# A change to a kernel

A Trainium2 kernel in raw Bass. Each change is traced through the code before it is run; then its result is given, and at the end why.

## The inputs

From the reference program:

~~~python
D_MODEL = 2048
BATCH = 1
SEQ = 256
DEPTH = 1
CHUNK = 64
HEAD_DIM = 128
SWA_Q_HEADS = 8
SWA_KV_HEADS = 2
WINDOW = 128
WINDOW_CHUNKS = WINDOW // CHUNK
SB_HEADS = 8
SB_BLOCK = 128
DN_HEADS = 8
DN_CONV = 4
SWA_Q_W = SWA_Q_HEADS * HEAD_DIM
SWA_KV_W = SWA_KV_HEADS * HEAD_DIM
SB_W = SB_HEADS * HEAD_DIM
DN_W = DN_HEADS * HEAD_DIM
IN_WIDTHS = (SWA_Q_W, SWA_KV_W, SWA_KV_W,
             SB_W, SB_W, SB_W,
             3 * DN_W, DN_HEADS, DN_HEADS, DN_W,
             D_MODEL, D_MODEL, D_MODEL)
N_IN = sum(IN_WIDTHS)
N_GROUPS = 4
EXPERTS_PER_GROUP = 8
N_EXPERTS = N_GROUPS * EXPERTS_PER_GROUP
TOP_K = 2
D_EXPERT = 512
MOE_BLOCK = 128
PLE_DIM = 256
kernel_name = "hybrid_swa_stickbreak_gdn_hiermoe"
~~~

The reference program's inputs, by name, type and shape:

~~~text
x: float32 [1, 256, 2048]
p: float32 [1, 1, 256, 256]
mix_norm: float32 [1, 2048]
w_in: float32 [1, 2048, 14864]
swa_q_norm: float32 [1, 128]
swa_k_norm: float32 [1, 128]
swa_sinks: float32 [1, 8]
sb_q_norm: float32 [1, 128]
sb_k_norm: float32 [1, 128]
dn_conv: float32 [1, 4, 3072]
dn_a_log: float32 [1, 8]
dn_dt_bias: float32 [1, 8]
dn_out_norm: float32 [1, 128]
w_branch_a: float32 [1, 1024, 2048]
w_branch_b: float32 [1, 1024, 2048]
w_branch_c: float32 [1, 1024, 2048]
w_out: float32 [1, 2048, 2048]
ffn_norm: float32 [1, 2048]
w_group: float32 [1, 2048, 4]
b_group: float32 [1, 4]
w_router: float32 [1, 2048, 32]
b_router: float32 [1, 32]
w_e_gate: float32 [1, 32, 2048, 512]
w_e_up: float32 [1, 32, 2048, 512]
w_e_down: float32 [1, 32, 512, 2048]
ple_norm: float32 [1, 2048]
w_ple_gate: float32 [1, 2048, 2048]
w_ple_proj: float32 [1, 256, 2048]
~~~

## The kernel

This version passes the check below. Parts that the changes do not touch are left out, as marked.

~~~python
import concourse.bass as bass
from concourse import mybir
from contextlib import ExitStack
F32 = mybir.dt.float32
F32R = mybir.dt.float32r
I32 = mybir.dt.int32
ALU = mybir.AluOpType
ACT = mybir.ActivationFunctionType
AX = mybir.AxisListType
ds = bass.ds
P = 128
D = 2048
KT = D // P
S = 256
# ... lines 15 to 23 left out
NE, NG, EPG = 32, 4, 8
DE = 512
WIN = 32
NSLOT = 2 * S
# ... lines 28 to 30 left out
BIG = 1e30
F_NGC, F_BETA, F_BEG, F_KD, F_SINK, F_CONV = 0, 2, 4, 6, 8, 9
NF = 21
SMALL = 20
EXP_LN_SET = 6
PAIRS, PRO = 4, 4
NG_U, NU = 72, 88
def gate_units(i):
    return range(4) if i == 0 else range(6 * i - 2, 6 * i + 2)
def branch_units(i):
    return range(6 * i + 8, 6 * i + 10) if i < 11 else range(70, 72)
def out_units(n):
    return range(NG_U + 4 * n, NG_U + 4 * n + 4)
FIRST = 17
TRANSPOSE_AT = (26, 44, 62, 73)
PL_PIECE = (0, 1, 3, 4)
CHUNK_BANK = (0, 1, 2, 3, 4, 5, 0, 1)
ACC_BANK = (6, 4, 2, 0)
CHUNK_ORDER = (0, 1, 4, 5, 2, 3, 6, 7)
def hybrid_trunk(nc, x, p, mix_norm, w_in, swa_q_norm, swa_k_norm, swa_sinks, sb_q_norm, sb_k_norm, dn_conv,
                 dn_a_log, dn_dt_bias, dn_out_norm, w_branch_a, w_branch_b, w_branch_c, w_out, ffn_norm, w_group,
                 b_group, w_router, b_router, w_e_gate, w_e_up, w_e_down, ple_norm, w_ple_gate, w_ple_proj, out):
    ctx = ExitStack()
    with ctx:
        def sb(name, shape, dt=F32):
            return ctx.enter_context(nc.sbuf_tensor(name, shape, dt))
# ... lines 57 to 63 stand in the diff
        base.update(x3T_in=("xnT_in", 8))
        for b in range(PAIRS):
            base[f"ufull{b}"] = (f"full{b}", 16 * (1 + 2 * NH))
        base["u_hi"], base["u_lo"] = ("w_hi", PRO + 8 * NH), ("v_lo", 4 * NH + 1)
        for b in PL_PIECE:
            base[f"plfull{b}"] = (f"mfull{b}", 16 * (NE // 2 if b < 2 else NE))
        def sem(name):
            name = base.get(name, (name, 0))[0]
            if name not in sems:
                sems[name] = ctx.enter_context(nc.semaphore(name))
            return sems[name]
        def event(name, n):
            name, before = base.get(name, (name, 0))
            return sem(name), n + before
        ring_at = -(-nc.sbuf_base // 32) * 32
        ring = sb("ring", [P, 24576])
        x_tok_at = -(-nc.sbuf_base // 32) * 32
        x_tok = sb("x_tok", [P, TT, D])
        xnT_at = -(-nc.sbuf_base // 32) * 32
        xnT = sb("xnT", [P, KT, S])
        mo_at = -(-nc.sbuf_base // 32) * 32
        mo = sb("mo", [P, 10240])
        hp_at = -(-nc.sbuf_base // 32) * 32
        hp = sb("hp", [P, 4096])
        outs = mo[:, 4096:10240].rearrange("p (b h s) -> p b h s", b=3, h=NH)
        Gb = hp[:, 0:2048].rearrange("p (h s) -> p h s", h=NH)
# ... lines 90 to 102 left out
        za, sp = tmp(384), tmp(384)
# ... lines 104 to 111 left out
        abw, abT = r_dn[:, 0:S], r_dn[:, S:2 * S]
# ... lines 113 to 116 left out
        raw_dn = sb("raw_dn", [P, 3, 3 + S])
# ... lines 118 to 130 left out
        ident, ones, nones, negL, upper = (sb(n, [P, P]) for n in ("ident", "ones", "nones", "negL", "upper"))
# ... lines 132 to 135 left out
        iota = sb("iota", [P, NSLOT + WIN])
        ioi = xnT[:, :, :].rearrange("p t s -> p (t s)")[:, 0:NSLOT + WIN].bitcast(I32)
        wr = sb("wr", [P, KT, NG + NE])
        lg = sb("lg", [P, TT, NG + NE])
        desc = sb("desc", [P, NG + NE])
        rt = raw_dn[:, :, :].rearrange("p a b -> p (a b)")[:, 0:768].rearrange("p (i t e) -> p i t e", i=12, t=TT)
        rsm = sb("rsm", [P, 16, TT])
        thr = sb("thr", [NE, 8])
        cntb, nwb = raw_sb[0:NE, 0, 0:P], raw_sb[0:NE, 0, P:S]
        cmp8 = sb("cmp8", [NE, 8])
        posw = sb("posw", [P, 4, NE])
        jobs = sb("jobs", [1, 3, NE], I32)
# ... lines 148 to 150 left out
        lT = raw_sb[0:NG + NE, 1, :]
# ... lines 152 to 155 left out
        swT = tail[:, 768:1024].rearrange("p (t s) -> p t s", t=TT)
        hh, hT, eg = tail[:, 1024:1152], tail[:, 1152:1280], tail[:, 1280:1408]
        ysb = raw_dn[:, :, :].rearrange("p a b -> p (a b)")[:, 0:512]
# ... lines 159 to 180 left out
        m_flat = [ring[:, 4096 * i:4096 * i + 4096].rearrange("p (a n) -> p a n", a=1) for i in range(6)]
        m_flat += [xnT[:, :, :].rearrange("p t s -> p (t s)").rearrange("p (a n) -> p a n", a=1),
                   mo[:, 4096:8192].rearrange("p (a n) -> p a n", a=1)]
        m_gu = [m_flat[i][:, 0, :].rearrange("p (t n) -> p t n", t=8) for i in range(8)]
# ... lines 185 to 190 left out
        bank = [ctx.enter_context(nc.psum_tensor(f"bank{i}", [P, 512], F32)) for i in range(8)]
# ... lines 192 to 201 left out
        weg_v = w_e_gate.rearrange("a e (p t) n -> p (a e) (t n)", p=P)
        weu_v = w_e_up.rearrange("a e (p t) n -> p (a e) (t n)", p=P)
# ... lines 204 to 212 left out
        def _(sp):
            sp.dma_start(x_tok[:], x.rearrange("a (t p) n -> p (a t) n", p=P)).then_inc(sem("x_in"), 16)
            sp.dma_start(ng[:], mix_norm.rearrange("a (t p) -> p (a t)", p=P)).then_inc(sem("ng_in"), 16)
            for s, c in enumerate((SWK, SWK + P)):
                sp.dma_start(slot[s], w_in_v[:, :, c:c + P]).then_inc(sem(f"full{s}"), 16)
# ... lines 218 to 233 left out
            assert len(small) == SMALL
            for s, c in enumerate((SWV, SWV + P)):
                sp.dma_start(slot[2 + s], w_in_v[:, :, c:c + P]).then_inc(sem(f"full{2 + s}"), 16)
            for s in range(8):
                sp.wait_ge(*event("tile_mm", s + 1))
                sp.dma_start(slot[s % PAIRS], w_in_v[:, :, ds(tile_cols(s, 0), P)]).then_inc(sem(f"full{s % PAIRS}"), 16)
            with sp.Fori(1, NH) as h:
                for s in range(8):
                    sp.wait_ge(*event("tile_mm", 8 * h + s + 1))
                    sp.dma_start(slot[s % PAIRS], w_in_v[:, :, ds(tile_cols(s, 1) + (h - 1) * P, P)])\
                        .then_inc(sem(f"full{s % PAIRS}"), 16)
            def unit_load(u):
                if u < PAIRS:
                    sp.wait_ge(*event("tile_mm", 8 * NH + u + 1))
                else:
                    sp.wait_ge(*event("unit_mm", u - PAIRS + 1))
                if u >= NG_U:
                    n, k = (u - NG_U) // 4, 4 * ((u - NG_U) % 4)
                    of = w_out_v[:, k:k + 4, 512 * n:512 * n + 512]
                else:
                    for i in range(12):
                        n, b = i // 3, i % 3
                        if u in gate_units(i):
                            k = 4 * (u - gate_units(i)[0])
                            of = w_in_v[:, k:k + 4, GATE + b * D + 512 * n:GATE + b * D + 512 * n + 512]
                        if u in branch_units(i):
                            k = 4 * (u - branch_units(i)[0])
# ... lines 261 to 266 stand in the diff
                    return sp.dma_start(m_flat[i], weu_v[:, ds(e, 1), (i - 2) * 4096:(i - 2) * 4096 + 4096])
                return sp.dma_start(m_down[i - 4], wed_v[:, ds(e, 1), 2 * (i - 4):2 * (i - 4) + 2, :])
            for u in range(NU):
                unit_load(u)
                if u == 74:
                    for j in range(TT):
                        sp.dma_start(pin[:, j, :], p.rearrange("l a (t p) n -> p (l a t) n", p=P)[:, j, :])\
                            .then_inc(sem("p_in"), 16)
                    sp.wait_ge(*event("unit_mm", gate_units(11)[3] + 1))
                    sp.dma_start(x_tok[:], x.rearrange("a (t p) n -> p (a t) n", p=P)).then_inc(sem("x_in"), 16)
                if u in (78, 80):
                    i = 4 + (u - 78) // 2
                    sp.wait_ge(*event("mT_lo", 8))
                    expert_piece(i, 0).then_inc(sem(f"mfull{i}"), 16)
                if u in (82, 84):
                    i = (u - 82) // 2
                    sp.wait_ge(*event("unit_mm", NG_U))
                    expert_piece(i, 1, 1).then_inc(sem(f"mfull{i + 6}"), 16)
            for i in (0, 2, 1, 3):
                sp.wait_ge(*event("unit_mm", NU - 2 + 2 * (i % 2)))
                expert_piece(i, 0).then_inc(sem(f"mfull{i}"), 16)
            sp.dma_start(wpp, wpp_v).then_inc(sem("wpp_in"), 16)
            sp.wait_ge(*event("jobs", 1))
            def blocks_before(e):
                return sp.value_load(jobs[0:1, 1, ds(e, 1)], min_val=1, max_val=64)
            def later_pieces(h, odd):
                e = 2 * h + odd
                if not (isinstance(h, int) and h == 0):
                    before = blocks_before(e - 1)
                    for i in range(2):
                        sp.wait_ge(*event(f"mused{i}", before))
                        expert_piece(i, e, odd).then_inc(sem(f"mfull{i + 6 * odd}"), 16)
                before = blocks_before(e)
                for i in range(2, 6):
                    sp.wait_ge(*event(f"mused{i}" if i < 5 else "y_mm", before))
                    expert_piece(i, e).then_inc(sem(f"mfull{i}"), 16)
            later_pieces(0, 1)
            with sp.Fori(1, NE // 2) as h:
                for odd in range(2):
                    later_pieces(h, odd)
            before = blocks_before(NE - 1)
            blocks = before + sp.value_load(jobs[0:1, 0, NE - 1:NE], min_val=0, max_val=7) + 1
            for u in range(NPL):
                if u < 4:
                    sp.wait_ge(*event(f"mused{PL_PIECE[u]}", before if u < 2 else blocks))
# ... lines 312 to 322 left out
        def _(pool):
            sel_ = pool.affine_select
            pool.iota(ioi, pattern=[[1, NSLOT + WIN]], base=0, channel_multiplier=0)
            pool.memset(ident[:], 0.0)
            pool.memset(ones[:], 1.0)
# ... lines 328 to 331 left out
            pool.drain()
# ... lines 333 to 336 left out
            sel_(out=upper[:], in_=ones[:], compare_op=ALU.is_gt, fill=0.0, base=0, pattern=[[1, P]], channel_multiplier=-1)
# ... lines 338 to 342 left out
            sel_(out=cumc, in_=ones[:], compare_op=ALU.is_ge, fill=0.0, base=0, pattern=[[1, P]], channel_multiplier=-1)
            sel_(out=sufc, in_=ones[:], compare_op=ALU.is_gt, fill=0.0, base=0, pattern=[[-1, P]], channel_multiplier=1)
            pool.drain()
            pool.memset(masksw[CH:P, 1, CH:P], -BIG)
            pool.drain()
            pool.memset(masksw[0:CH, 0, CH:P], -BIG)
            pool.memset(masksw[0:CH, 2, CH:P], -BIG)
            pool.drain()
            pool.memset(masksw[:, 1, 0:CH], -BIG)
            pool.tensor_scalar(desc[:, 0:NG], iota[:, 0:NG], -1.0, float(NG), ALU.mult, ALU.add)
            pool.tensor_scalar(desc[:, NG:NG + NE], iota[:, 0:NE], -1.0, float(NE), ALU.mult, ALU.add)
            pool.tensor_scalar(thr[:], iota[0:NE, 0:8], float(WIN), float(WIN), ALU.mult, ALU.add)
            pool.drain().then_inc(sem("consts"), 1)
            def lo(p, t):
                pool.wait_ge(*event("w_hi", t + 1))
                pool.tensor_tensor(wl[p][:], slot[p], wh[p][:], ALU.subtract).then_inc(sem("w_lo"), 1)
            lo(0, 0)
            for i in range(8):
                t, k = i // 4, 4 * (i % 4)
                pool.wait_ge(*event("x_hi", i + 1))
                pool.tensor_tensor(xl[:, k:k + 4, t * P:t * P + P], xnT[:, k:k + 4, t * P:t * P + P],
                                   xh[:, k:k + 4, t * P:t * P + P], ALU.subtract).then_inc(sem("x_lo"), 1)
            lo(1, 1)
            pool.wait_ge(*event("small_in", 16 * SMALL))
            pool.tensor_copy(abh[:], abw)
            pool.drain()
            pool.tensor_tensor(abl[:], abw, abh[:], ALU.subtract).then_inc(sem("ab_parts"), 1)
            def lo_pieces(p, t):
                pool.wait_ge(*event("w_hi", t + 1))
                for k in range(0, KT, 4):
                    i = pool.tensor_tensor(wl[p][:, k:k + 4, :], slot[p][:, k:k + 4, :], wh[p][:, k:k + 4, :], ALU.subtract)
                i.then_inc(sem("w_lo"), 1)
            for s in range(1, 8, 2):
                lo_pieces(s % PAIRS, s + PRO)
            with pool.Fori(1, NH) as h:
# ... lines 378 to 383 stand in the diff
            pe.wait_ge(*event("ident", 1))
            def transposes(src, ready, evac, base):
                for i in range(8):
                    t, k = i // 4, 4 * (i % 4)
                    if i % 4 == 0:
                        pe.wait_ge(*event(ready, base // 4 + t + 1))
                    if i >= 4:
                        pe.wait_ge(*event(evac, base + i - 3))
                    for j in range(4):
                        m = pe.transpose(bank[2 + i % 4][:, j * P:j * P + P], src(t, k + j), ident[:])
                    m.then_inc(sem(evac + "_in"), 1)
            transposes(lambda t, k: x_n[:, t, k * P:k * P + P], "x_n", "xnT", 0)
            def tile(to, p, t, lo, part=0, parts=1, hold=None):
                steps = [(w_, x_, k) for w_, x_ in ((wh[p], xh), (wh[p], xl), (wl[p], xh)) for k in range(KT)]
                n = len(steps) // parts
                if part == 0:
                    pe.wait_ge(*event("w_hi", t + 1))
                for i in range(part * n, part * n + n):
                    w_, x_, k = steps[i]
                    if parts == 1 and i == KT:
                        pe.wait_ge(*event("x_lo", 8))
                    if i == 2 * KT:
                        pe.wait_ge(*event(*lo))
                    if hold and i == part * n + n - 1:
                        hold()
                    m = mm(to, w_[:, k, :], x_[:, k, :], start=(i == 0), stop=(i == len(steps) - 1))
# ... lines 410 to 415 left out
            mm(bank[6][:, 0:60], ones[0:1, :], rows[0:1, 0:60], start=True, stop=True).then_inc(sem("rows_bc"), 1)
# ... lines 417 to 420 left out
            m.then_inc(sem("abT"), 1)
            pe.wait_ge(*event("abT_sb", 1))
            pe.wait_ge(*event("rb", 1))
            for t in range(TT):
                m = pe.transpose(bank[6][:, 64 + 16 * t:80 + 16 * t], abT[0:16, t * P:t * P + P], ident[0:16, 0:16])
            m.then_inc(sem("ab_tok"), 1)
# ... lines 427 to 429 left out
            mm(bank[2][:], ones[:], sq_sb, start=True, stop=True).then_inc(sem("ksw_ss"), 1)
# ... lines 431 to 433 left out
            m.then_inc(sem("vT"), 1)
            def dense(h, q, hold=None):
                s = q // 4
                if q % 4 == 0 and not (isinstance(h, int) and 8 * h + s < 2):
# ... lines 438 to 442 left out
            def mix(m, n, dense):
# ... lines 444 to 446 left out
                mm(bank[5][:], ones[:], sq_sb, start=True, stop=True).then_inc(sem("sb_ss"), 1)
# ... lines 448 to 453 left out
                mm(bank[5][:], ones[:], sq_dn, start=True, stop=True).then_inc(sem("dn_ss"), 1)
# ... lines 455 to 457 left out
                mm(bank[5][:, 0:S], ones[:], sq_sw, start=True, stop=True).then_inc(sem("sw_ss"), 1)
# ... lines 459 to 462 left out
                mm(bank[3][:, 0:S], kk[:, 0:P], qk_sb[:, 0:S], start=True, stop=False, skip_group_check=True)
                mm(bank[3][:, S:S + P], kk[:, P:S], qk_sb[:, P:S], start=False, stop=False, skip_group_check=True)\
# ... lines 465 to 481 left out
                kT = kT_sw[:, ds(m // 4, 1), :].rearrange("p a s -> p (a s)")
# ... lines 483 to 486 left out
                mm(bank[3][:, 0:S], negL[:], sp[:, 0:S], start=False, stop=False, skip_group_check=True)
                mm(bank[3][:, P:S], nones[:], sp[:, S:S + P], start=False, stop=False, skip_group_check=True)
                mm(bank[3][:, S:S + P], negL[:], sp[:, S:S + P], start=False, stop=True, skip_group_check=True)\
# ... lines 490 to 500 left out
                for r in range(6):
# ... lines 502 to 518 left out
                    if r == 0:
                        pe.wait_ge(*event("sw_pT", n))
                        pe.wait_ge(*event("sb_v", n))
                        mm(bank[2][:, 0:S], v_sw[:, 0:P], pT[:, 0:S], start=True, stop=False, skip_group_check=True)
                        mm(bank[2][:, P:S], v_sw[:, P:S], pT[:, S:3 * P], start=False, stop=True, skip_group_check=True)\
                            .then_inc(sem("sw_av"), 1)
                    if r == 1:
                        pe.wait_ge(*event("sb_a", n))
                        pe.wait_ge(*event("sw_out", n))
                        mm(bank[2][:, S:2 * S], v_sb[:, 0, :], am[:, 0:S], start=True, stop=False, skip_group_check=True)
                        mm(bank[2][:, S + P:2 * S], v_sb[:, 1, :], am[:, S:3 * P], start=False, stop=True,
                           skip_group_check=True).then_inc(sem("sb_av"), 1)
# ... lines 531 to 566 left out
                mm(bank[5][:, 0:S], ones[:], sq_dn[:, 0:S], start=True, stop=True).then_inc(sem("dn_oss"), 1)
# ... lines 568 to 573 left out
            mm(bank[7][:, 16:32], sufc, gt[:, 4, :], start=True, stop=True).then_inc(sem("gc"), 1)
            for q in range(4, 32):
                dense(0, q)
                if q % 2 == 1 and q // 2 - 2 < 8:
# ... lines 578 to 581 left out
                    mm(bank[4 + i % 2][:], ones[:], (cv if i % 2 == 0 else ex)[:, 0:512], start=True, stop=True)\
                        .then_inc(sem("diag_mm"), 1)
            with pe.Fori(1, NH) as h:
                mix(h - 1, h, lambda q, hold=None: dense(h, q, hold))
            def unit(u, to, hi, lo, k0, first, last, a=0, b=24, hold=None):
# ... lines 587 to 590 left out
                for j in range(a, b):
# ... lines 592 to 598 left out
                    m = mm(to[t][:], x_(k0 + k, t), w_[p][:, k, :], start=(first and j < 8 and k == 0),
# ... lines 600 to 606 left out
            def first_gates(q, hold=None):
# ... lines 608 to 612 left out
                at, end = 96 * (q - q0) // n, 96 * (q - q0 + 1) // n
                while at < end:
                    b = min(end, at // 24 * 24 + 24)
                    gate_unit(i, at // 24, at % 24, b - at // 24 * 24, hold if b == end else None)
                    at = b
# ... lines 618 to 655 left out
            def part_logits(n):
                pe.wait_ge(*event("x1T", 2 * n + 2))
                for k in range(4):
                    m = mm(bank[6][0:NG + NE, 0:S], wr[:, 4 * n + k, :], x1T[n % 2][:, k, :], start=(n + k == 0),
                           stop=(n == 2 and k == 3))
                if n == 2:
                    m.then_inc(sem("lT_mm"), 1)
# ... lines 663 to 666 left out
                if n >= 2:
                    pe.wait_ge(*event("x1", 2 * n - 2))
                for j in range(4):
                    if n == 0:
                        pe.wait_ge(*event("mT_lo", 2 * j + 2))
                    unit(out_units(n)[j], bank[2 * (n % 2):2 * (n % 2) + 2], lambda k, t: mh[:, k, tok(t)],
                         lambda k, t: ml[:, k, tok(t)], 4 * j, j == 0, j == 3)
                    if n == 0 and j == 0:
                        merged_transposes(3)
                    if n and j == 1:
                        x1_transposes(n - 1)
                    if n and j == 2:
                        part_logits(n - 1)
            x1_transposes(3)
            pe.wait_ge(*event("lT", 1))
            for t in range(TT):
                pe.wait_ge(*event("x1T", 7 + t))
                logits = bank[7][:, t * 36:t * 36 + 36]
                mm(logits, lT[:, t * P:t * P + P], ident[0:NG + NE, 0:NG + NE], start=True, stop=False)
                for k in range(4):
                    m = mm(logits, x1T[1][:, k, t * P:t * P + P], wr[:, 12 + k, :], start=False, stop=(k == 3))
            m.then_inc(sem("logits"), 1)
            pe.wait_ge(*event("p_in", 32))
            for j in range(2):
                for t in range(TT):
                    m = pe.transpose(bank[0][:, (2 * j + t) * P:(2 * j + t) * P + P], pin[:, t, j * P:j * P + P], ident[:])
# ... lines 693 to 707 stand in the diff
            def combine(v, t):
                if t == 0:
                    pe.wait_ge(*event("y", v))
                pe.wait_ge(*event("x2", 2 * v - 1 + t))
# ... lines 712 to 718 stand in the diff
                    for j in range(4):
                        m = mm(bank[0][32 * j:32 * j + 32, :], selw[:, t, :], h_rows[:, t, 512 * j:512 * j + 512],
                               start=(t == 0), stop=(t == 1))
                m.then_inc(sem("xg_mm"), 1)
                combine(v, 0).then_inc(sem("c_mm"), 1)
                pe.wait_ge(*event("xg", v))
                for q in range(4):
                    m = pe.transpose(bank[1][:, q * P:q * P + P], xg[:, q * P:q * P + P], ident[:])
# ... lines 727 to 733 stand in the diff
                            m = mm(bank[b][32 * j:32 * j + 32, 0:P], xw[:, 8 * (i % 2) + k, :],
# ... lines 735 to 753 stand in the diff
                pe.transpose(bank[2][:, S:S + P], hh, ident[:]).then_inc(sem("hT_mm"), 1)
                pe.wait_ge(*event("hidT", v))
                for i in range(2):
                    pe.wait_ge(*event(f"mfull{4 + i}", full))
                    for a in range(2):
                        for j in range(4):
                            c = 2 * i + a
                            m = mm(bank[3][32 * j:32 * j + 32, :], hT[:, 32 * c:32 * c + 32],
                                   m_down[i][:, 0, a, j * 512:j * 512 + 512], start=(c == 0), stop=(c == 3))
                    if i == 1:
                        m.then_inc(sem("y_mm"), 1)
                    else:
                        m.then_inc(sem("mused4"), 1)
# ... lines 767 to 776 stand in the diff
                        m = mm(bank[t][:], kT_sw[:, j, t * P:t * P + P], wpp[:, j, ds(n * 512, 512)],
                               start=(j == 0), stop=(j == 1))
                m.then_inc(sem("pple_mm"), 1)
# ... lines 780 to 789 stand in the diff
            more = pe.value_load(jobs[0:1, 0, NE - 1:NE], min_val=0, max_val=7)
            w0 = pe.value_load(jobs[0:1, 1, NE - 1:NE], min_val=0, max_val=64)
            def last_rows(i):
                t, j = i // 4, i % 4
                if i >= 6:
                    pe.wait_ge(*event("x3_lo", i - 5))
                mm(bank[CHUNK_BANK[i]][:], swT[32 * j:32 * j + 32, t, :], ysb[32 * j:32 * j + 32, :], start=True, stop=True)\
                    .then_inc(sem("last_mm"), 1)
            def chunk_T(i):
                t, j = i // 4, i % 4
                pe.wait_ge(*event("x2_last", i + 1))
                for k in range(4):
                    m = pe.transpose(bank[CHUNK_BANK[i]][:, k * P:k * P + P],
                                     x_tok[:, t, (4 * j + k) * P:(4 * j + k) * P + P], ident[:])
                m.then_inc(sem("x3T_in"), 1)
            def ple_mm(u, t, product, ks=range(8), first=False, last=False):
                x_, w_ = ((x3h, plh[u % 2]), (x3l, plh[u % 2]), (x3h, pll[u % 4]))[product]
                for k in ks:
                    m = mm(bank[ACC_BANK[u // 2] + t][:], x_[:, 8 * (u % 2) + k, t * P:t * P + P], w_[:, k, :],
                           start=(first and k == 0), stop=(last and k == 7))
                return m
            pe.wait_ge(*event("y", w0 + more + 2))
            pe.wait_ge(*event("x2", 2 * (w0 + more) + 3))
            for i in range(6):
                last_rows(i)
            for i in range(6):
# ... lines 816 to 818 left out
            for q in range(4):
# ... lines 820 to 824 left out
                for product in range(2):
                    for t in range(TT):
                        pe.wait_ge(*event(("x3_hi", "x3_lo")[product], CHUNK_ORDER.index(4 * t + q) + 1))
                        m = ple_mm(u, t, product, ks, first=(q == 0 and product == 0))
# ... lines 829 to 835 left out
            for u in range(2, NPL - 1):
                pe.wait_ge(*event("p_hi", 2 * u + 2))
                for product in range(3):
                    if product == 2:
                        pe.wait_ge(*event("p_lo", u + 1))
                    for t in range(TT):
                        m = ple_mm(u, t, product, first=(u % 2 == 0 and product == 0), last=(u % 2 == 1 and product == 2))
# ... lines 843 to 855 left out
        def _(act):
# ... lines 857 to 861 left out
            def inverse_root(to, of, scale):
                f(to, of, ACT.Ln, scale=scale, bias=epsb[:, 0:1])
                act.drain()
                return f(to, to, ACT.Exp, scale=-0.5)
            load_exp_ln()
            def mean_squares(ready):
                for t in range(TT):
                    f(dump, x_tok[:, t, :], ACT.Square, accum_out=rs2[:, t:t + 1])
                    act.drain()
# ... lines 871 to 874 left out
            def hi(h, s):
                p, before = s % PAIRS, 0 if isinstance(h, int) and h < 0 else 1 + 2 * h + s // PAIRS
                act.wait_ge(*event(f"full{p}", 16 * (before + 1)))
# ... lines 878 to 886 left out
            act.wait_ge(*event("abT", 1))
            f(abT[0:16, :], bank[7][0:16, 0:S], ACT.Copy).then_inc(sem("abT_sb"), 1)
# ... lines 889 to 891 left out
            act.wait_ge(*event("ksw_ss", 1))
# ... lines 893 to 896 left out
            act.wait_ge(*event("vT", 1))
# ... lines 898 to 902 left out
            act.drain()
            f(gt[:, 1, :], gt[:, 1, :], ACT.Exp, scale=-1.0)
            act.drain()
# ... lines 906 to 910 left out
            def decay_rows(i):
# ... lines 912 to 914 left out
                act.drain().then_inc(sem("Gb"), 1)
# ... lines 916 to 920 left out
            def mix(n, evac, hi, sigmoid_conv):
                act.drain()
# ... lines 923 to 942 left out
                act.drain()
                f(za, za, ACT.Exp, scale=-1.0)
                act.drain()
# ... lines 946 to 948 left out
                f(eG, Gb[:, ds(n - 1, 1), P:S].rearrange("p a s -> p (a s)"), ACT.Exp).then_inc(sem("dn_eg"), 1)
# ... lines 950 to 971 left out
                for r in range(5):
                    act.wait_ge(*event("dn_sqr", 6 * n - 5 + r))
                    f(pm, pm_psum, ACT.Copy).then_inc(sem("dn_roundp"), 1)
                    if r == 0:
                        act.wait_ge(*event("sw_av", n))
                        f(outs[:, 0, ds(n - 1, 1), :].rearrange("p a s -> p (a s)"), bank[2][:, 0:S], ACT.Copy)\
# ... lines 978 to 983 left out
                    if r == 2:
                        evac(3)
                        act.wait_ge(*event("sb_av", n))
                        f(outs[:, 1, ds(n - 1, 1), :].rearrange("p a s -> p (a s)"), bank[2][:, S:2 * S], ACT.Copy)\
# ... lines 988 to 1014 left out
            with act.Fori(1, NH) as h:
# ... lines 1016 to 1030 left out
            def x1_squares(n):
                for t in range(TT):
                    act.wait_ge(*event("x1", 2 * n + t + 1))
                    f(ysb, x_tok[:, t, n * 512:n * 512 + 512], ACT.Square,
                      accum_out=sm[:, 4 * t + n:4 * t + n + 1])
                    act.drain()
# ... lines 1037 to 1053 left out
            act.wait_ge(*event("lT_mm", 1))
            f(lT, bank[6][0:NG + NE, 0:S], ACT.Copy).then_inc(sem("lT"), 1)
# ... lines 1056 to 1058 left out
            act.drain()
            inverse_root(rs2[:, 4:6], rs2[:, 0:2], 1.0 / D).then_inc(sem("x1_rms"), 1)
            act.drain()
# ... lines 1062 to 1068 left out
            act.drain().then_inc(sem("gexps"), 1)
            def window(v):
                act.wait_ge(*event("gate_mm", v))
                f(eg, bank[0][:, 0:P], ACT.Sigmoid).then_inc(sem("gate_sig"), 1)
                act.wait_ge(*event("swT_mm", v))
                f(swT, bank[2][:, 0:S].rearrange("p (t n) -> p t n", t=TT), ACT.Copy).then_inc(sem("swT"), 1)
                act.wait_ge(*event("hT_mm", v))
                f(hT, bank[2][:, S:S + P], ACT.Copy).then_inc(sem("hidT"), 1)
                act.wait_ge(*event("y_mm", v))
                f(ysb, bank[3][:], ACT.Copy).then_inc(sem("y"), 1)
            act.wait_ge(*event("jobs", 1))
            with act.Fori(0, NE) as e:
                more = act.value_load(jobs[0:1, 0, ds(e, 1)], min_val=0, max_val=7)
                w0 = act.value_load(jobs[0:1, 1, ds(e, 1)], min_val=0, max_val=64)
                with act.Fori(0, more + 1) as w:
                    window(w0 + w + 1)
# ... lines 1085 to 1113 left out
            for t in range(TT):
                f(dump3, x_tok[:, t, :], ACT.Square, accum_out=rs2[:, t:t + 1])
                act.drain()
            inverse_root(rs2[:, 4:6], rs2[:, 0:2], 1.0 / D)
            act.drain()
# ... lines 1119 to 1129 left out
        def _(dve):
            tt, ts, stt = dve.tensor_tensor, dve.tensor_scalar, dve.scalar_tensor_tensor
            def nxt():
                dve.drain()
# ... lines 1134 to 1143 left out
            for t in range(TT):
                ts(x_n[:, t, :], x_tok[:, t, :], rs2[:, 4 + t:5 + t], None, ALU.mult).then_inc(sem("x_n"), 1)
            dve.wait_ge(*event("ng_in", 16))
            evac_T(xnT, "xnT", ng)
            def lo(p, t):
                dve.wait_ge(*event("w_hi", t + 1))
                tt(wl[p][:], slot[p], wh[p][:], ALU.subtract).then_inc(sem("v_lo"), 1)
# ... lines 1151 to 1156 left out
            ts(gains[:, 5:6], gains[:, 2:3], HS, None, ALU.mult)
            ts(gains[:, 6:7], gains[:, 0:1], HS, None, ALU.mult)
            dve.wait_ge(*event("rows_bc", 1))
# ... lines 1160 to 1166 left out
            dve.wait_ge(*event("ab_tok", 1))
# ... lines 1168 to 1172 left out
            ts(gt[:, 5, :], gt[:, 5, :], 1.0, None, ALU.add)
# ... lines 1174 to 1176 left out
            dve.wait_ge(*event("gc", 1))
            dve.tensor_copy(gt[:, 6:8, :].rearrange("p i n -> p (i n)"), bank[7][:, 0:32]).then_inc(sem("gc_sb"), 1)
            nxt()
            ts(head[:, F_NGC:F_NGC + 2, :], g_(6), -1.0, None, ALU.mult)
# ... lines 1181 to 1192 left out
            for i in range(8):
# ... lines 1194 to 1198 left out
                if i >= 1:
                    j = i - 1
                    if j % 2 == 0:
                        dve.wait_ge(*event("Gb", j // 2 + 1))
                        dve.engine_nop().then_inc(sem("diag_bc"), 1)
# ... lines 1204 to 1210 left out
            dve.drain().then_inc(sem("head"), 1)
            def tap(j, n):
                if j == 0:
                    dve.wait_ge(*event("raw", 8 * n - 5))
                    dve.tensor_copy(hc[:], head[:, F_CONV:NF, ds(n - 1, 1)].rearrange("p f a -> p (f a)"))
                nxt()
                for part in range(3):
                    o, w = cv[:, part * S:part * S + S], hc[:, 4 * part + j:4 * part + j + 1]
                    if j == 0:
                        ts(o, raw_dn[:, part, 0:S], w, None, ALU.mult)
# ... lines 1221 to 1227 left out
            def mix(n, next_tap, next_silu, lo):
                one = ds(n - 1, 1)
                dve.drain()
                dve.tensor_copy(hs[:], head[:, 0:F_CONV, one].rearrange("p f a -> p (f a)"))
                dve.tensor_copy(v_sw, vt_sw[:, ds((n - 1) // 4, 1), :].rearrange("p a s -> p (a s)"))
# ... lines 1233 to 1252 left out
                tt(spd, spd, bc(upper[:].unsqueeze(1), [P, 2, P]), ALU.mult).then_inc(sem("sb_sp"), 1)
# ... lines 1254 to 1260 left out
                ts(sm[:, 2:4], sm[:, 0:2], hs[:, F_SINK:F_SINK + 1], -1.0, ALU.max, ALU.mult).then_inc(sem("sw_max"), 1)
# ... lines 1262 to 1281 left out
                ts(smx[:, 0:P], smx[:, 0:P], sm[:, 10:11], None, ALU.mult)
                ts(smx[:, P:3 * P], smx[:, P:3 * P], sm[:, 11:12], None, ALU.mult).then_inc(sem("sw_pr"), 1)
# ... lines 1284 to 1325 left out
            with dve.Fori(1, NH) as h:
                mix(h, lambda j: tap(j, h + 1), lambda: silu(h + 1), lambda s: lo(s % PAIRS, 8 * h + s + PRO) if s % 2 == 0 else None)
            def unit_lo(u):
                dve.wait_ge(*event("u_hi", u + 1))
                tt(ul[u % PAIRS], unit_slot[u % PAIRS], uh[u % PAIRS], ALU.subtract).then_inc(sem("u_lo"), 1)
            def o_lo(b):
                dve.wait_ge(*event("o_hi", b + 1))
                tt(ol[:, b, :, :], outs[:, b, :, :], oh[:, b, :, :], ALU.subtract).then_inc(sem("o_lo"), 1)
            mix(NH, lambda j: None, lambda: o_lo(0), lambda s: (unit_lo(s), o_lo(1) if s == 8 else None))
            def prod(i):
# ... lines 1336 to 1343 left out
                for t in range(TT):
                    if b:
                        tt(macc[t], macc[t], esig[t], ALU.add).then_inc(sem("merging"), 1)
                    else:
                        dve.engine_nop().then_inc(sem("merging"), 1)
            def merged_lo(n):
                for t in range(TT):
                    dve.wait_ge(*event("mT_hi", 2 * n + t + 1))
                    tt(ml[:, 4 * n:4 * n + 4, t * P:t * P + P], bank[6 + t][:].rearrange("p (k n) -> p k n", k=4),
                       mh[:, 4 * n:4 * n + 4, t * P:t * P + P], ALU.subtract).then_inc(sem("mT_lo"), 1)
# ... lines 1354 to 1385 left out
            dve.wait_ge(*event("logits", 1))
# ... lines 1387 to 1392 left out
            g4 = rt[:, 0, :, 0:NG]
# ... lines 1394 to 1396 left out
            ts(R(6), R(0), -1.0, None, ALU.mult)
# ... lines 1398 to 1404 left out
            gm = rt[:, 1, :, 0:NG]
            ts(gm, g4, 1.0, BIG, ALU.subtract, ALU.mult)
            nxt()
            el = rt[:, 2]
# ... lines 1409 to 1416 left out
            def first_max(m, first, one_hot, scratch):
                dve.tensor_reduce(R(m), el, AX.X, ALU.max)
                nxt()
                tt(scratch, el, b8(m, NE), ALU.is_equal)
                nxt()
                tt(scratch, scratch, bc(desc[:, NG:].unsqueeze(1), [P, TT, NE]), ALU.mult)
                nxt()
                dve.tensor_reduce(R(first), scratch, AX.X, ALU.max)
                nxt()
                tt(one_hot, bc(desc[:, NG:].unsqueeze(1), [P, TT, NE]), b8(first, NE), ALU.is_equal)
                nxt()
            oh1, oh2 = rt[:, 3], rt[:, 4]
            first_max(2, 3, oh1, rt[:, 5])
            stt(el, oh1, -3e38, el, ALU.mult, ALU.add)
            nxt()
            first_max(4, 5, oh2, rt[:, 5])
            tt(R(7), R(4), R(2), ALU.subtract).then_inc(sem("maxes"), 1)
            O = rt[:, 6]
            tt(O, oh1, oh2, ALU.add).then_inc(sem("chosen"), 1)
            dve.wait_ge(*event("pT_mm", 1))
            dve.tensor_copy(kT_sw[:].rearrange("p j s -> p (j s)"), bank[0][:]).then_inc(sem("pT"), 1)
            dve.wait_ge(*event("counts", 1))
            dve.tensor_copy(cntb, bank[6][0:NE, 128:256])
            nxt()
            tt(cmp8[:], bc(cntb[:, 0:1], [NE, 8]), thr[:], ALU.is_gt)
            nxt()
            dve.tensor_reduce(thr[:, 0:1], cmp8[:], AX.X, ALU.add)
            nxt()
            ts(nwb, bc(thr[:, 0:1], [NE, P]), 1.0, None, ALU.add).then_inc(sem("windows"), 1)
            dve.wait_ge(*event("gexps", 1))
            ts(R(10), R(8), 1.0, None, ALU.add)
            nxt()
            tt(R(10), R(10), R(9), ALU.mult)
            nxt()
            dve.reciprocal(R(11), R(10))
            nxt()
            tt(R(12), R(11), R(8), ALU.mult)
            nxt()
            tt(rt[:, 7], oh1, b8(11, NE), ALU.mult)
# ... lines 1456 to 1474 stand in the diff
                    dve.tensor_copy(pple[:, t, ds(n * 512, 512)], bank[t][:])
            def add(v, t):
                dve.wait_ge(*event("c_mm", 2 * v - 1 + t))
                for j in range(4):
                    o = x_tok[:, t, j * 512:j * 512 + 512]
                    i = tt(o, o, bank[4 + j][:], ALU.add)
                i.then_inc(sem("x2"), 1)
            def window(v, c):
                for t in range(TT):
                    i = ts(selw[:, t, :], iota[:, ds(c, WIN)], pw[:, t:t + 1], None, ALU.is_equal)
                i.then_inc(sem("selw"), 1)
                dve.wait_ge(*event("xg_mm", v))
                dve.tensor_copy(xg, bank[0][:]).then_inc(sem("xg"), 1)
                dve.wait_ge(*event("xw_mm", v))
                tt(xw.rearrange("p (j q) s -> p q j s", j=4), bank[1][:].rearrange("p (q j s) -> p q j s", q=4, j=4),
                   bc(ngf[:].rearrange("p (j q) -> p q j", j=4).unsqueeze(3), [P, 4, 4, WIN]), ALU.mult)\
                    .then_inc(sem("xw"), 1)
                add(v, 0)
                dve.wait_ge(*event("gate_sig", v))
                tt(eg, eg, bank[0][:, 0:P], ALU.mult)
                for t in range(TT):
                    i = ts(sw[:, t, :].rearrange("p (j s) -> p j s", j=4), bc(iota[:, ds(c, WIN)].unsqueeze(1), [P, 4, WIN]),
                           pw[:, t:t + 1], pw[:, 2 + t:3 + t], ALU.is_equal, ALU.mult)
                i.then_inc(sem("sw"), 1)
                nxt()
                dve.wait_ge(*event("up_mm", v))
# ... lines 1501 to 1509 stand in the diff
                    c = nc.s_assert_within(c0 + w * WIN, 0, NSLOT, skip_runtime_bounds_check_because=
                                           "a window starts before its expert's last slot")
                    window(w0 + w + 1, c)
            expert(0)
            projected(0)
            with dve.Fori(1, 4) as e:
                expert(e)
                projected(e)
            with dve.Fori(4, NE) as e:
                expert(e)
            def chunk_add(i):
                t, j = i // 4, i % 4
                o = x_tok[:, t, j * 512:j * 512 + 512]
                dve.wait_ge(*event("last_mm", i + 1))
                tt(o, o, bank[CHUNK_BANK[i]][:], ALU.add).then_inc(sem("x2_last"), 1)
            def chunk_lo(i):
                t, j = i // 4, i % 4
                hi = x3h[:, 4 * j:4 * j + 4, t * P:t * P + P]
                dve.wait_ge(*event("x3_hi", CHUNK_ORDER.index(i) + 1))
                tt(x3l[:, 4 * j:4 * j + 4, t * P:t * P + P], bank[CHUNK_BANK[i]][:].rearrange("p (k n) -> p k n", k=4), hi,
                   ALU.subtract).then_inc(sem("x3_lo"), 1)
            def ple_lo(u):
                for k in range(8):
                    if k % 4 == 0:
                        dve.wait_ge(*event("p_hi", 2 * u + k // 4 + 1))
                    i = stt(pll[u % 4][:, k, :], pl_slot[u % 4][:, k, :], ngp[:, 8 * (u % 2) + k:8 * (u % 2) + k + 1],
                            plh[u % 2][:, k, :], ALU.mult, ALU.subtract)
# ... lines 1537 to 1577 left out
~~~

## The check

Each version is built for the chip and then run in the instruction-level simulator with its race detector on. The run must end, and the outputs must be finite and agree with the reference within bounds. A version can fail by a data race, a semaphore race, a deadlock, NaN or inf, wrong values, a read of memory that it has not written, or a refusal by the build. The simulator fills memory that was never written with NaN and refuses most reads of bytes that still belong to an earlier tile.

## Change 1, to the kernel above

~~~diff
--- before.py
+++ after.py
@@ -57,7 +57,7 @@
         sems = {}
         base = {name: (group, i) for group, names in (
             ("pool_step", ("iota", "ident", "consts")),
-            ("pe_step", ("rows_bc", "abT", "ab_tok", "ksw_ss", "vT", "gc", "lT_mm", "logits", "pT_mm", "counts", "slots")),
+            ("pe_step", ("rows_bc", "abT", "ab_tok", "ksw_ss", "vT", "gc", "lT_mm", "logits", "pT_mm", "counts", "places", "slots")),
             ("act_step", ("x_rms", "abT_sb", "ksw_sq", "ksw_rt", "v_raw", "vt_sw", "ab_sp", "gc_exp", "x1_rms", "gexps")),
             ("dve_step", ("eps", "rb", "kT_sw", "ab_v", "g", "gc_sb", "maxes", "chosen", "pT", "windows",
                           "jobs"))) for i, name in enumerate(names)}
@@ -261,6 +261,10 @@
                             of = w_br_v[b][:, k:k + 4, 512 * n:512 * n + 512]
                 sp.dma_start(unit_slot[u % PAIRS], of).then_inc(sem(f"ufull{u % PAIRS}"), 16)
             def expert_piece(i, e, odd=0):
+                if isinstance(e, int) and e == 0 and i < 2:
+                    return sp.dma_start(m_flat[i], weu_v[:, ds(e, 1), i * 4096:i * 4096 + 4096])
+                if isinstance(e, int) and e == 0 and i < 4:
+                    return sp.dma_start(m_flat[i], weg_v[:, ds(e, 1), (i - 2) * 4096:(i - 2) * 4096 + 4096])
                 if i < 2:
                     return sp.dma_start(m_flat[i + 6 * odd], weg_v[:, ds(e, 1), i * 4096:i * 4096 + 4096])
                 if i < 4:
@@ -378,6 +382,10 @@
                 for s in range(1, 8, 2):
                     lo_pieces(s % PAIRS, 8 * h + s + PRO)
             lo_pieces(1, 8 * NH + 1 + PRO)
+            pool.wait_ge(*event("jobs", 1))
+            pool.memset(swT, 0.0)
+            pool.memset(ysb, 0.0)
+            pool.drain().then_inc(sem("y"), 1)
         @block.tensor
         def _(pe):
             mm = pe.matmul
@@ -693,15 +701,16 @@
             m.then_inc(sem("pT_mm"), 1)
             pe.wait_ge(*event("chosen", 1))
             O = rt[:, 6]
+            mm(bank[6][0:NE, 128:256], O[:, 0, :], ones[:], start=True, stop=False)
+            mm(bank[6][0:NE, 128:256], O[:, 1, :], ones[:], start=False, stop=True).then_inc(sem("counts"), 1)
             mm(bank[7][:, 0:32], upper[:], O[:, 0, :], start=True, stop=False, skip_group_check=True)
             mm(bank[7][:, 32:64], upper[:], O[:, 1, :], start=False, stop=False, skip_group_check=True)
             mm(bank[7][:, 32:64], ones[:], O[:, 0, :], start=False, stop=False, skip_group_check=True)
-            mm(bank[6][0:NE, 128:256], O[:, 0, :], ones[:], start=True, stop=False)
-            mm(bank[6][0:NE, 128:256], O[:, 1, :], ones[:], start=False, stop=True).then_inc(sem("counts"), 1)
             pe.wait_ge(*event("windows", 1))
             for t in range(TT):
-                mm(bank[7][:, t * 32:t * 32 + 32], cntb, upper[0:NE, 0:NE], start=False, stop=(t == 1),
-                   skip_group_check=True)
+                m = mm(bank[7][:, t * 32:t * 32 + 32], cntb, upper[0:NE, 0:NE], start=False, stop=(t == 1),
+                       skip_group_check=True)
+            m.then_inc(sem("places"), 1)
             mm(bank[2][:, 0:32], cntb, upper[0:NE, 0:NE], start=True, stop=True)
             mm(bank[2][:, 32:64], nwb, upper[0:NE, 0:NE], start=True, stop=True)
             mm(bank[2][:, 64:96], nwb, ident[0:NE, 0:NE], start=True, stop=True).then_inc(sem("slots"), 1)
@@ -712,7 +721,8 @@
                 for j in range(4):
                     m = mm(bank[4 + j][:], swT[32 * j:32 * j + 32, t, :], ysb[32 * j:32 * j + 32, :], start=True, stop=True)
                 return m
-            def window(v, gate_full, full, odd):
+            def window(v, gate_full, full, odd, first=False):
+                at = (2, 3, 0, 1) if first else (0, 1, 2, 3)
                 pe.wait_ge(*event("selw", v))
                 pe.wait_ge(*event("hidden", v))
                 for t in range(TT):
@@ -727,7 +737,7 @@
                 m.then_inc(sem("xw_mm"), 1)
                 pe.wait_ge(*event("xw", v))
                 for i, b in ((0, 0), (1, 0), (2, 1), (3, 1)):
-                    piece, n = (i + 6 * odd, gate_full) if i < 2 else (i, full)
+                    piece, n = (at[i] + 6 * odd, gate_full) if i < 2 else (at[i], full)
                     pe.wait_ge(*event(f"mfull{piece}", n))
                     for k in range(8):
                         for j in range(4):
@@ -735,19 +745,19 @@
                                    m_gu[piece][:, k, j * P:j * P + P], start=(i % 2 == 0 and k == 0),
                                    stop=(i % 2 == 1 and k == 7))
                             if i == 2 and k == 0 and j == 0:
-                                m.then_inc(sem("mused1"), 1)
+                                m.then_inc(sem(f"mused{at[1]}"), 1)
                     if i == 1:
                         m.then_inc(sem("gate_mm"), 1)
                         combine(v, 1).then_inc(sem("c_mm"), 1)
                     elif i == 3:
                         m.then_inc(sem("up_mm"), 1)
                     else:
-                        m.then_inc(sem(f"mused{i}"), 1)
+                        m.then_inc(sem(f"mused{at[i]}"), 1)
                 pe.wait_ge(*event("sw", v))
                 for t in range(TT):
                     m = pe.transpose(bank[2][:, t * P:t * P + P], sw[:, t, :], ident[:])
                     if t == 0:
-                        m.then_inc(sem("mused3"), 1)
+                        m.then_inc(sem(f"mused{at[3]}"), 1)
                 m.then_inc(sem("swT_mm"), 1)
                 pe.wait_ge(*event("swT", v))
                 pe.wait_ge(*event("hidden", v + 1))
@@ -767,10 +777,11 @@
             def expert(h, odd):
                 e = 2 * h + odd
                 gate_full, full = (h + 1) * 16, (e + 1) * 16
+                first = isinstance(h, int) and e == 0
+                w0 = 0 if first else pe.value_load(jobs[0:1, 1, ds(e, 1)], min_val=0, max_val=64)
                 more = pe.value_load(jobs[0:1, 0, ds(e, 1)], min_val=0, max_val=7)
-                w0 = pe.value_load(jobs[0:1, 1, ds(e, 1)], min_val=0, max_val=64)
                 with pe.Fori(0, more + 1) as w:
-                    window(w0 + w + 1, gate_full, full, odd)
+                    window(w0 + w + 1, gate_full, full, odd, first)
             def ple_part(n):
                 for t in range(TT):
                     for j in range(2):
@@ -780,10 +791,9 @@
             pe.wait_ge(*event("jobs", 1))
             pe.wait_ge(*event("h_tok", 2))
             pe.wait_ge(*event("wpp_in", 16))
-            with pe.Fori(0, 2) as h:
-                for odd in range(2):
-                    expert(h, odd)
-                    ple_part(2 * h + odd)
+            for e in range(4):
+                expert(e // 2, e % 2)
+                ple_part(e)
             with pe.Fori(2, NE // 2) as h:
                 for odd in range(2):
                     expert(h, odd)
@@ -1456,19 +1466,16 @@
             tt(rt[:, 8], oh2, b8(12, NE), ALU.mult)
             nxt()
             tt(posw[:, 2:4, :], rt[:, 7], rt[:, 8], ALU.add)
-            dve.wait_ge(*event("slots", 1))
+            dve.wait_ge(*event("places", 1))
             pos = bank[7][:, 0:64].rearrange("p (t e) -> p t e", t=TT)
             stt(rt[:, 9], pos, 1.0, O, ALU.add, ALU.mult)
+            dve.wait_ge(*event("slots", 1))
             dve.tensor_copy(jobs[0:1, 2, :], bank[2][0:1, 0:32])
             dve.tensor_copy(jobs[0:1, 1, :], bank[2][0:1, 32:64])
             ts(jobs[0:1, 0, :], bank[2][0:1, 64:96], 1.0, None, ALU.subtract).then_inc(sem("jobs"), 1)
-            nxt()
-            ts(posw[:, 0:2, :], rt[:, 9], 1.0, None, ALU.subtract)
-            dve.memset(swT, 0.0)
-            dve.memset(ysb, 0.0)
-            dve.drain().then_inc(sem("y"), 1)
-            dve.engine_nop().then_inc(sem("hidden"), 1)
+            ts(posw[:, 0:2, :], rt[:, 9], 1.0, None, ALU.subtract).then_inc(sem("hidden"), 1)
             dve.engine_nop().then_inc(sem("x2"), 1)
+            nxt()
             def projected(n):
                 dve.wait_ge(*event("pple_mm", n + 1))
                 for t in range(TT):
@@ -1501,9 +1508,12 @@
                 tt(hh, eg, bank[1][:, 0:P], ALU.mult).then_inc(sem("hidden"), 1)
                 add(v, 1)
             def expert(e):
+                if not isinstance(e, int):
+                    w0 = dve.value_load(jobs[0:1, 1, ds(e, 1)], min_val=0, max_val=64)
+                    c0 = dve.value_load(jobs[0:1, 2, ds(e, 1)], min_val=0, max_val=NSLOT)
+                else:
+                    w0 = c0 = 0
                 more = dve.value_load(jobs[0:1, 0, ds(e, 1)], min_val=0, max_val=7)
-                w0 = dve.value_load(jobs[0:1, 1, ds(e, 1)], min_val=0, max_val=64)
-                c0 = dve.value_load(jobs[0:1, 2, ds(e, 1)], min_val=0, max_val=NSLOT)
                 dve.tensor_copy(pw[:], posw[:, :, ds(e, 1)].rearrange("p a e -> p (a e)"))
                 nxt()
                 with dve.Fori(0, more + 1) as w:
~~~

### Trace

1. Hunks in order.
 - `base`: "places" enters `pe_step` between "counts" and "slots".
 - `expert_piece`: for e=0, slots 0,1 take up weights and slots 2,3 take gate weights.
 - Pool: waits for `jobs`, memsets `swT` and `ysb`, drains, increments `y`.
 - PE routing: the `counts` matmuls (bank 6) go before bank 7's; `places` is incremented after bank 7's last matmul.
 - `window`: `at` permutes pieces and `mused` names.
 - PE `expert`: w0=0 when first; experts 0 to 3 unrolled.
 - DVE: the stt on bank 7 waits `places`, the job copies wait `slots`; the memsets leave; `hidden` rides on the posw op; `nxt()` moves below it.
 - DVE `expert`: w0=c0=0 for an int e.

2. Semaphore numbering. `pe_step` indices are rows_bc 0, abT 1, ab_tok 2, ksw_ss 3, vT 4, gc 5, lT_mm 6, logits 7, pT_mm 8, counts 9, places 10, slots 11. PE still issues counts, places, slots in that order, so the waits are for 10, 11 and 12. Each value is reached by one increment on one in-order engine. The numbering holds.

3. PSUM bits. Bank 7's first matmul writes 0:32 with start=True and clears the bank's bits. The first write to 32:64 finds clear bits and overwrites; the later ones add. Moving the bank 6 group ahead does not touch bank 7. Both follow `event("chosen", 1)`, which is after the DVE's use of the logits. `places` sits on the t=1 matmul, and PE matmuls complete in order, so both halves of `pos` are final.

4. Does PE write bank 7 while the stt reads it? After `places`, PE writes bank 2 only. Next comes `combine(1, 0)`, into banks 4 to 7, behind `hidden` 1, `y` 1 and `x2` 1. `hidden` 1 is on the posw op, later than the stt on the same strict FIFO queue. No bank conflict here. Bank 2 is read by the job copies, and its next PE write waits for `sw`, also later on DVE.

5. Pool memset against live data. `ysb` is raw_dn columns 0:512; `rt` is columns 0:768 with 64 per index. So `ysb` covers rt 0 to 7, including O (384:448) and rt 7 (448:512). PE's reads of O precede `slots`, which DVE waits for before `jobs`. DVE's reads of rt 7 (posw 2:4) and of O (the stt) precede the op carrying `jobs`. Pool waits `jobs`. The one rt access left is rt 9, at 576:640, outside `ysb`. The memset is safe from it.

6. `y` now has Pool as first incrementer, then ACT. ACT's first increment follows `y_mm` 1, which follows PE's `combine(1, 0)`, which waits `y` >= 1. ACT's writes to `swT` and `ysb` in its `window` also come after PE passed that wait. The wait cannot be met by the wrong increment. GpSimd may write both tiles, since they are in SBUF.

7. Expert 0 weights. Slots 2,3 hold gate halves; slots 0,1 hold up halves.
 - PE with at=(2,3,0,1): i=0 reads slot 2 at mfull2>=16; i=1 slot 3; i=2 slot 0; i=3 slot 1, all at 16.
 - xw uses 8*(i%2)+k, so the halves match.
 - Increments per window: mused2 at the end of i=0, mused3 at the first matmul of i=2, mused0 at the end of i=2, mused1 at the first transpose. Each slot is released after its last read, and each count rises by one per window as before.

8. Reload. For expert 1 SP waits mused2, mused3, mused4 and `y_mm` for the block count of expert 0, then fills slots 2 to 5. Its gate is in slots 6,7. Expert 2's gate waits mused0 and mused1 for the same count. With two windows in expert 0 all reach 2. Expert 1 uses at=(0,1,2,3): pieces 6,7 at gate_full=16, pieces 2,3 at full=32. A middle expert, 16: gate_full=144, full=272. Expert 31: gate_full=256, full=512. No stall and no early overwrite.

9. Constants. w0 and c0 come from a product with `upper`, filled by `ALU.is_gt` and therefore strict; column 0 sums nothing, so both are 0 for expert 0. `0 + w * WIN` is still an expression of the loop register. PE's `ple_part(e)` takes Python ints into `ds`, which is ordinary. DVE's loops still run expert 0, then 1 to 3 with `projected`.

10. DVE instruction order after the change:
 - `stt(rt[:, 9], pos, 1.0, O, ALU.add, ALU.mult)`
 - wait `slots`
 - two tensor_copy into `jobs`, one ts into `jobs` with the increment
 - `ts(posw[:, 0:2, :], rt[:, 9], 1.0, None, ALU.subtract)`
 - nop for `x2`, then `nxt()`.
 
 Is rt 9's write ordered with its read? Before, `nxt()`, a `dve.drain()`, stood between the job ts and the posw ts. It now stands after the posw ts.

11. Could another edge close it? `slots` comes from PE, and PE's path to it waits `chosen` and `windows`, both incremented before the stt; nothing tells PE that the stt has finished. The stt carries no increment. `jobs` is awaited by SP, PE, ACT and Pool, and DVE does not wait for it here. So no semaphore or drain lies between writer and reader of columns 576:640.

12. Do the three intervening ops suffice? The Trainium skill's Vector engine page says the pipeline flush does not make a same-engine read-after-write safe, and also that on silicon one intervening op removed the stale read. On the chip the value would probably be right. The check, however, looks for an order, and issue order alone is not one; the printed routing code places `nxt()` before each such read, for example before `tt(posw[:, 2:4, :], ...)`. How the detector treats distance is not shown, which leaves some doubt.

13. Neighbours of the moved `nxt()`. The pw copy from `posw` and DVE's value_load of `jobs` still come after the drain. `hidden` on the posw op itself fires at its completion, which serves PE.

14. Weighing. Numbering, bit clearing, piece swap, reload counts, the `y` hand-over and the constants hold. The open place is rt 9, written by the stt and read by the posw op with neither drain nor wait, on every schedule. The forecast is a data race reported on that read, with a pass if the detector accepts distance on one engine.

Verdict before the run: it fails with a data race (chance of passing: 30 in 100).

### Result

The version failed with a data race.

~~~text
RaceCondition: Single-core race (core 0)
READ(raw_dn) without proper synchronization with prior op WRITE(raw_dn) which is DVE instruction #744, but this READ is only synchronized with DVE instructions through #742.
Prior Instruction I-8125 : DVE TensorScalarPtr wait:S[pe_step]>=11 out=[dt.float32@raw_dn_set+576:[[777, 128], [1, 64]]] in=[dt.float32@bank7_set:[[512, 128], [1, 64]], 1, dt.float32@raw_dn_set+384:[[777, 128], [1, 64]]] op0=AluOpType.add reverse0=False op1=AluOpType.mult reverse1=False apply_transpose=False is_tensor_scalar_addr=False is_scalar_tensor_tensor=True is_tensor_tensor_scan=False negate_second_output=False 
Current Instruction I-8130 : DVE TensorScalarPtr out=[dt.float32@posw_set:[[128, 128], [1, 64]]] in=[dt.float32@raw_dn_set+576:[[777, 128], [1, 64]], 1] op0=AluOpType.subtract reverse0=False op1=AluOpType.bypass reverse1=False apply_transpose=False is_tensor_scalar_addr=False is_scalar_tensor_tensor=False is_tensor_tensor_scan=False negate_second_output=False  update:S[hidden]++1
~~~

## Trying a fix

Steps 10 and 11 found it. READ I-8130 is the posw op with `hidden`; the prior WRITE, I-8125 or DVE #744, is the stt into `rt[:, 9]`, at `raw_dn` offset 576. Synchronization through #742 stops before #744. A drain before the read supplies the order.

~~~diff
--- before.py
+++ after.py
@@ -1474,4 +1474,5 @@
             dve.tensor_copy(jobs[0:1, 1, :], bank[2][0:1, 32:64])
             ts(jobs[0:1, 0, :], bank[2][0:1, 64:96], 1.0, None, ALU.subtract).then_inc(sem("jobs"), 1)
+            nxt()
             ts(posw[:, 0:2, :], rt[:, 9], 1.0, None, ALU.subtract).then_inc(sem("hidden"), 1)
             dve.engine_nop().then_inc(sem("x2"), 1)
~~~

The added `nxt()` drains the stt before the posw op reads `rt[:, 9]`. The later `nxt()` stays, so the copy into `pw` still follows a drained `posw`. No semaphore count or space total changes, and `jobs` is still raised before the new drain. The remaining risk is a fault the first stop hid, in Pool's memsets of `swT` and `ysb`, the unrolled experts or the swapped pieces; the printed orders there hold, so a pass is likely. Chance of passing: 88 in 100.

The patched version passed the check.

The run confirms that one drain before the posw `ts` satisfies the check with the rest of change 1 kept; the patched version was not run on a chip. The patch cures the fault. It gives up issuing that `ts`, and with it `hidden`, before the ops on `jobs` have drained. A `nxt()` directly after the stt, ahead of the wait on `slots`, would order the same pair.

## Why change 1 failed

The rule is what this checker asks: issue order on DVE does not order a write before a later DVE read, even with three other DVE ops between. A drain or a wait reached from the writer is needed, as the race message shows. Before the change, the `nxt()` after the `jobs` ops protected this read.

On a chip harm is unlikely. The Trainium skill's Vector engine page says one intervening DVE op removed the stale read in its measured cases, and three stand here. That page measured other shapes, and this kernel was not run on a chip.

The trace in hindsight. The forecast was right. Steps 10 and 11 decided it, by finding the moved drain and showing that `slots` carries no news of the stt. The message's wait on `pe_step` of 11 matches step 2.

Step 4 has a false line: "Next comes `combine(1, 0)`". After bank 2, `window` first issues the `xg_mm` matmuls into bank 0, behind `selw` and `hidden`. The conclusion on bank 7 stands.

Step 12's doubt, whether the checker accepts distance on one engine, is settled: three intervening ops did not satisfy it. The piece swap, the counts and the `y` hand-over stay in the patched version, which passed.

To carry over. When a change moves a drain or reorders DVE ops around one, list each tile written since the last drain and look for a drain or a wait reached from that writer before each same-engine read. Unrelated ops in between, or a wait on an engine that never waited for the writer, do not satisfy this checker.
